# A change to a kernel

A Trainium2 kernel in raw Bass. Each change is traced through the code before it is run; then its result is given, and at the end why.

## The inputs

From the reference program:

~~~python
D_MODEL = 1024
BATCH = 1
SEQ = 1024
DEPTH = 2
MEM_LEN = 256
A_HEADS = 8
A_HEAD_DIM = 64
IDX_HEADS = 4
IDX_DIM = 64
TOPK_MAX = 256
B_HEADS = 4
B_QK_DIM = 64
B_V_DIM = 2 * B_QK_DIM
MIX_WIDTH = A_HEADS * A_HEAD_DIM + B_HEADS * B_V_DIM
MEM_HEADS = 4
MEM_HEAD_DIM = D_MODEL // MEM_HEADS
D_FF = 2816
CONV_WIDTH = 3
ROPE_THETA = 500000.0
ROPE_FRACTION = 4
Q_BLOCK = 128
EPS = 1e-6
SPLITS = (A_HEADS * A_HEAD_DIM, A_HEAD_DIM, A_HEAD_DIM,
          IDX_HEADS * IDX_DIM, IDX_DIM, IDX_HEADS,
          2 * B_HEADS * B_QK_DIM, 2 * B_HEADS * B_QK_DIM, B_HEADS * B_V_DIM)
IN_WIDTH = sum(SPLITS)
kernel_name = 'hybrid_dsa_diffattn_convglu_trunk'
_drawn_inputs = setup_inputs
def setup_inputs(seed: int = 0) -> dict:
    key = jax.random.key(seed)
    ks = jax.random.split(key, 24)
    f32 = jnp.float32
    def nrm(k, shape, scale):
        return jax.random.normal(k, shape, f32) * scale
    def gain(k, shape):
        return 1.0 + 0.02 * jax.random.normal(k, shape, f32)
    offset = jax.random.randint(ks[2], (BATCH, 1), 0, 1024, dtype=jnp.int32)
    positions = offset + jnp.arange(SEQ, dtype=jnp.int32)[None, :]
    return {
        'x': nrm(ks[0], (BATCH, SEQ, D_MODEL), 1.0),
        'mem': nrm(ks[1], (BATCH, MEM_LEN, D_MODEL), 1.0),
        'positions': positions,
        'mix_norm_g': gain(ks[3], (DEPTH, D_MODEL)),
        'w_in': nrm(ks[4], (DEPTH, D_MODEL, IN_WIDTH), D_MODEL ** -0.5),
        'lambda_q1': nrm(ks[5], (DEPTH, B_QK_DIM), 0.1),
        'lambda_k1': nrm(ks[6], (DEPTH, B_QK_DIM), 0.1),
        'lambda_q2': nrm(ks[7], (DEPTH, B_QK_DIM), 0.1),
        'lambda_k2': nrm(ks[8], (DEPTH, B_QK_DIM), 0.1),
        'diff_norm_g': gain(ks[9], (DEPTH, B_V_DIM)),
        'w_out': nrm(ks[10], (DEPTH, MIX_WIDTH, D_MODEL), MIX_WIDTH ** -0.5),
        'mem_attn_norm_g': gain(ks[11], (DEPTH, D_MODEL)),
        'mem_norm_g': gain(ks[12], (DEPTH, D_MODEL)),
        'w_q_mem': nrm(ks[13], (DEPTH, D_MODEL, D_MODEL), D_MODEL ** -0.5),
        'w_kv_mem': nrm(ks[14], (DEPTH, D_MODEL, 2 * D_MODEL), D_MODEL ** -0.5),
        'w_o_mem': nrm(ks[15], (DEPTH, D_MODEL, D_MODEL), D_MODEL ** -0.5),
        'ffn_norm_g': gain(ks[16], (DEPTH, D_MODEL)),
        'w_gate_up': nrm(ks[17], (DEPTH, D_MODEL, 2 * D_FF), D_MODEL ** -0.5),
        'conv_w': nrm(ks[18], (DEPTH, CONV_WIDTH, D_FF), CONV_WIDTH ** -0.5),
        'conv_b': nrm(ks[19], (DEPTH, D_FF), 0.02),
        'w_down': nrm(ks[20], (DEPTH, D_FF, D_MODEL), D_FF ** -0.5),
        'final_norm_g': gain(ks[21], (D_MODEL,)),
    }
def setup_inputs(seed=0):
    import zlib
    import numpy as np
    out = dict(_drawn_inputs(seed))
    spreads = {}
    factors = {'diff_norm_g': 3.555,
     'mem_attn_norm_g': 8.0,
     'mem_norm_g': 8.0,
     'ffn_norm_g': 3.036,
     'conv_b': 4.238,
     'final_norm_g': 2.742}
    for name, (base, spread) in spreads.items():
        noise = np.random.default_rng([zlib.crc32(name.encode()), seed]).standard_normal(out[name].shape)
        drawn = base * np.exp(spread * noise) if base else spread * noise
        out[name] = __import__('jax').numpy.asarray(drawn.astype(out[name].dtype))
    for name, factor in factors.items():
        out[name] = (out[name] * factor).astype(out[name].dtype)
    return out
~~~

## The kernel

This version passes the check below. Parts that the changes do not touch are left out, as marked.

~~~python
from contextlib import ExitStack
import math
import numpy as np
import concourse.bass as bass
from concourse import mybir
DEPTH, T, D, MEM, F = 2, 1024, 1024, 256, 2816
P = 128
KC = D // P
NB = T // P
HALF = 512
A_HEADS, DH, I_HEADS, B_HEADS = 8, 64, 4, 4
TOPK = 256
# ... lines 13 to 31 left out
G_CB, G_CW, G_LAM = 33, 33 + NF, 33 + 4 * NF
# ... lines 33 to 176 left out
TAB_STEPS = 12
REFUSED = 16384.0
NORMS = 3
def program(nc, x, mem, pos, cols, gfin, w_in, w_out, w_q, w_kv, w_o, w_gu, w_dn, ident_in, vecs_in, cmask_in, h_spill, qk_spill, v_spill, cs_spill, act_spill, xm_spill, kv_spill, out):
# ... lines 181 to 183 left out
    with ctx:
# ... lines 185 to 189 left out
        AB_W = 18496
# ... lines 191 to 242 left out
        cs_raw = ab("cs_raw", [P, 2, T], start=AB_W - 2 * T)
# ... lines 244 to 278 left out
        ang = ab("ang", [P, T], start=0)
        turns_i = ab("turns_i", [P, T], i32)
        turns = ab("turns", [P, T])
# ... lines 282 to 284 left out
        lam_vec = ab("lam_vec", [P, DEPTH, 4 * DH])
        lam_j = ab("lam_j", [P, 2, DH])
        coff = [CONST]
        def cst(name, shape, dt=f32):
            t = at(name, shape, dt, coff[0])
            coff[0] += (int(np.prod(shape[1:])) * (1 if dt == u8 else 4) + 31) // 32 * 32
            return t
        ident_r, cmask_r = cst("ident_r", [P, P], f32r), cst("cmask_r", [P, P], f32r)
        ident, cmask = ident_r[:, :].bitcast(f32), cmask_r[:, :].bitcast(f32)
        ones = cst("ones", [P, P])
        vecs = cst("vecs", [P, 1])
        gf = cst("gf", [P, KC])
        packs = cst("packs", [P, DEPTH, G_LAM])
        eps = cst("eps", [P, 1])
        lam_s, lam_e, lam = cst("lam_s", [P, 2 * DEPTH]), cst("lam_e", [P, 2 * DEPTH]), cst("lam", [P, DEPTH])
        g_diff = cst("g_diff", [P, DEPTH])
        rcol_l, rcol = cst("rcol_l", [P, NB]), cst("rcol", [P, NB])
        junk = [cst(f"junk{k}", [P, (BY_VEC[-1 - k] + 1) * P], u8) for k in range(2)]
        kept = at("kept", [P, HALF], f32, coff[0])
        above = cst("above", [P, sum(qb + 1 for qb in BY_ACT) * P], u8)
        nsel = len(SEL)
        thr_i = cst("thr_i", [P, nsel], i32)
        nv = len(BY_VEC)
        search_at = TAB + 512
        (probe, base_p, over, need, below, keys_n, refused, fewest) = (
            at(n, [P, nsel], f32, search_at + 32 * k) for k, n in enumerate(("probe", "base_p", "over", "need", "below", "keys_n", "refused", "fewest")))
        (top, below_zero, low_scale, low_bias, low) = (
            at(n, [P, nsel], f32, search_at + 320 + 32 * k) for k, n in enumerate(("top", "below_zero", "low_scale", "low_bias", "low")))
        top_i, low_i, key, flip = (at(n, [P, nsel], i32, search_at + 480 + 32 * k) for k, n in enumerate(("top_i", "low_i", "key", "flip")))
        cnt, ties_ok = cst("cnt", [P, nsel]), cst("ties_ok", [P, nsel])
        nbb, smb = (cst(n, [P, 2, 2]) for n in ("nbb", "smb"))
        rcb = at("rcb", [P, B_HEADS * NB, 2], f32, TAB)
        ratio = cst("ratio", [P, 2])
        ssb, rsb = (at(n, [P, B_HEADS * NB], f32, TAB + 256 + 128 * k) for k, n in enumerate(("ssb", "rsb")))
        mxa, nba, sma, rca = (cst(n, [P, 2, 4]) for n in ("mxa", "nba", "sma", "rca"))
        qs, nqs = cst("qs", [P, NB]), cst("nqs", [P, NB])
        rcol_m, qs_m, nqs_m = (cst(n, [P, NB]) for n in ("rcol_m", "qs_m", "nqs_m"))
        sq_junk = cst("sq_junk", [P, 4, P], u8)
        signs = above[:, :].bitcast(i8)
        mxm, nbm, smm, rcm = mxa, nba, sma, rca
        ssm, sdm, rsm = (cst(n, [P, 2]) for n in ("ssm", "sdm", "rsm"))
        assert base + coff[0] <= nc.sbuf_usable_end, (base + coff[0], nc.sbuf_usable_end)
        thr = thr_i[:, :].bitcast(f32)
        ps = [ctx.enter_context(nc.psum_tensor(f"ps{s}", [P, T], f32)) for s in range(SETS)]
        sems = {}
        def sem(name):
            sems[name] = ctx.enter_context(nc.semaphore(name))
            return sems[name]
        const_dma, ident_dma, pos_dma, const_done, tab_step, out_dma = (
            sem(n) for n in ("const_dma", "ident_dma", "pos_dma", "const_done", "tab_step", "out_dma"))
        x_dma = [sem(f"x_dma{tb}") for tb in range(NB)]
        full = [sem(f"full{s}") for s in range(SETS)]
        drained = [sem(f"drained{s}") for s in range(SETS)]
        w_dma = [sem(f"w_dma{s}") for s in range(2)]
        (hi_done, lo_done, sq_done, acc_done, y_done, xhi_done, xlo_done, pack_dma, spill_dma, mem_dma,
         dve_step, src_done, idx_done, exb_done, xm_done, kvhi_done, kvlo_done, qmhi_done, pthi_done, rcolm_ready, sum_pool, xm_out, ab_ready, rca_ready,
         rstd_ready, exa_done, pa_pool, pa_dve, root_done, lam_step, ms_done, memn_done, out_read, nbm_ready, pm_ready,
         gate_c, conv_done, silu_done, ahi_done, alo_done, rsm_done, sum_done, phi_done, plo_done, product_done, first_kept, second_read, c12_read, c21_read, gate_done, ga_done, xraw_done, xsum_done, up_read, qhi_done, qlo_done, vb_read, v_out, idx_dma, idx_rest, qa_dma, probe_done, count_done, low_done, thr_done, halves_go,
         cs_out, cs_in, rcol_step, rcol_ready, xs_read, scaled) = (sem(n) for n in (
             "hi_done", "lo_done", "sq_done", "acc_done", "y_done", "xhi_done", "xlo_done", "pack_dma", "spill_dma",
             "mem_dma", "dve_step", "src_done", "idx_done",
             "exb_done", "xm_done", "kvhi_done", "kvlo_done", "qmhi_done", "pthi_done", "rcolm_ready", "sum_pool", "xm_out", "ab_ready", "rca_ready", "rstd_ready", "exa_done", "pa_pool", "pa_dve", "root_done", "lam_step", "ms_done",
             "memn_done", "out_read", "nbm_ready", "pm_ready", "gate_c", "conv_done", "silu_done",
             "ahi_done", "alo_done", "rsm_done", "sum_done", "phi_done", "plo_done", "product_done", "first_kept", "second_read", "c12_read", "c21_read", "gate_done", "ga_done", "xraw_done", "xsum_done", "up_read", "qhi_done", "qlo_done", "vb_read", "v_out", "idx_dma", "idx_rest",
             "qa_dma", "probe_done", "count_done", "low_done", "thr_done", "halves_go", "cs_out", "cs_in", "rcol_step", "rcol_ready", "xs_read", "scaled"))
        stack_dma = [sem(f"stack_dma{k}") for k in range(2)]
        v_dma = [sem(f"v_dma{k}") for k in range(2)]
        qa_last = sem("qa_last")
        xm_dma = sem("xm_dma")
        fr_dma = [sem(f"fr_dma{k}") for k in range(2)]
        kv_out = [sem(f"kv_out{k}") for k in range(2)]
        kv_in = [sem(f"kv_in{k}") for k in range(2)]
        hi_out = [sem(f"hi_out{k}") for k in range(2)]
        lo_out = [sem(f"lo_out{k}") for k in range(2)]
        back_dma = [sem(f"back_dma{k}") for k in range(2)]
        gu_dma = [sem(f"gu_dma{k}") for k in range(2)]
        act_out = [sem(f"act_out{k}") for k in range(2)]
        act_in = [sem(f"act_in{k}") for k in range(KC)]
        NR = len(TILES)
        per_layer = {
# ... lines 365 to 374 left out
            xhi_done: 5 * KC + NBL, xlo_done: 4 * KC + NBL, xs_read: KC - 1,
            stack_dma[0]: 16 * 36, stack_dma[1]: 16 * 36, back_dma[0]: 16 * 4, back_dma[1]: 16 * 4}
        per_layer.update({act_in[k]: 16 * len(range(k, NF, KC)) for k in range(KC)})
        X_MIX, X_OUT, X_QM, X_FF = 0, KC, 2 * KC, 3 * KC
        now = {"layer": 0}
        def after(eng, s, n):
            v = now["layer"] * per_layer[s] + n
            if v > 0:
                eng.wait_ge(s, v)
# ... lines 384 to 391 left out
        def wait_unit(eng, g):
            l, n = divmod(g, U)
            kind, i, _, _ = UNITS[n]
            if kind == "vb" and i[1] == 0:
                eng.wait_ge(vb_read, per_layer[vb_read] * l + i[0] + 1)
# ... lines 397 to 487 left out
        def _(sp):
# ... lines 489 to 510 left out
            def load_index():
                after(sp, spill_dma, 16 * KC)
                after(sp, xlo_done, KC)
# ... lines 514 to 681 left out
                    wait_drained(sp, ("VB", 1, 1))
                    sp.dma_start(v_spill[2:4, :, :].rearrange("h p t -> p h t"), vt[:, :, :]).then_inc(v_out, 16)
            now["layer"] = DEPTH - 1
            for tb in range(NB):
                wait_drained(sp, ("Y", tb))
                sp.dma_start(out[0, tb * P:(tb + 1) * P, :], tok_out[:, tb, :]).then_inc(out_dma, 16)
            sp.wait_ge(out_dma, 16 * NB)
        @block.gpsimd
        def _(pool):
            def split_lo(g):
                if g >= DEPTH * U:
                    return
                s, c = g % 2, UNITS[g % U][3]
                if g % U in (DOWN, DOWN + 1):
                    wait_product(pool, NQ - (2 if g % U == DOWN else 1))
                elif g >= 2:
                    wait_unit(pool, g - 2)
                if g % U in POOL_SPLITS:
                    pool.wait_ge(w_dma[s], 16 * (g // 2 + 1))
                    for ks in parts(g % U):
                        w = slice(ks[0] * c, (ks[-1] + 1) * c)
                        nc.gpsimd.tensor_copy(w_hi[s][:, w], raw[s][:, w]).then_inc(hi_done, 1)
                for i, ks in enumerate(parts(g % U)):
                    pool.wait_ge(hi_done, splits(g, i))
                    w = slice(ks[0] * c, (ks[-1] + 1) * c)
                    nc.gpsimd.tensor_tensor(w_lo[s][:, w], raw[s][:, w], w_hi[s][:, w].bitcast(f32), ALU.subtract).then_inc(lo_done, 1)
            def first_sum(q):
                dst, (x0, x1, op) = wait_sum_operands(pool, q), sum_operands(q)
                nc.gpsimd.tensor_tensor(dst, x0, x1, op).then_inc(sum_pool, 1)
            def scale_up(f):
                wait_drained(pool, ("GU", f))
                nc.gpsimd.tensor_tensor(up[:, 0:HALF], up[:, 0:HALF], rstd_f[:, 0:HALF], ALU.mult).then_inc(scaled, 1)
            def gate_up(f):
                after(pool, silu_done, f + 1)
                if f:
                    after(pool, scaled, f)
                    after(pool, c12_read, f)
                else:
                    wait_drained(pool, ("unit", U_AT["up", 0]))
                nc.gpsimd.tensor_tensor(cv[:, f % 2, :], cv[:, f % 2, :], up[:, :], ALU.mult).then_inc(ga_done, 1)
            def normalise_probabilities():
                for v, (qb, g) in enumerate(a_units()):
                    n = (qb + 1) * P
                    for i in range(N_POOL):
                        after(pool, rca_ready, 4 * v + i + 1)
                        nc.gpsimd.tensor_scalar(p_a[:, g, i, 0:n], p_a[:, g, i, 0:n], rca[:, v % 2, i:i + 1], None, ALU.mult).then_inc(pa_pool, 1)
            split_lo(0)
            for l in range(DEPTH):
                now["layer"] = l
                for n in range(1, U + 1):
                    if n == DOWN:
                        first_sum(0)
                        first_sum(1)
                        gate_up(0)
                        for f in range(1, NF - 1):
                            scale_up(f)
                            gate_up(f)
                    split_lo(l * U + n)
                    if n == N_PROJ:
                        normalise_probabilities()
                    if n == DOWN:
                        scale_up(NF - 1)
                    if n == DOWN + 1:
                        gate_up(NF - 1)
        @block.scalar
        def _(act):
            now["layer"] = 0
            A = nc.scalar.activation
            def split_hi(n):
                g = now["layer"] * U + n
                if g >= DEPTH * U:
                    return
                s, c = g % 2, UNITS[g % U][3]
                act.wait_ge(w_dma[s], 16 * (g // 2 + 1))
                if g % U in (DOWN, DOWN + 1):
                    wait_product(act, NQ - (2 if g % U == DOWN else 1))
                elif g >= 2:
                    wait_unit(act, g - 2)
# ... lines 760 to 773 left out
            def root(i):
                job = ("ssq", i)
                wait_full(act, job)
                A(rstds[i][:, :], bank(job)[:, :], ACT.Ln, scale=1.0 / D, bias=eps[:, 0:1]).then_inc(drained_of(job), 1)
                wait_drained(act, job)
                A(rstds[i][:, :], rstds[i][:, :], ACT.Exp, scale=-0.5).then_inc(rstd_ready, 1)
            def root_columns(i):
                job, r = ("ssqc", i), now["layer"] + i // NORMS
                wait_full(act, job)
                A(rcol_l[:, :], bank(job)[:, 0:NB], ACT.Ln, scale=1.0 / D, bias=eps[:, 0:1]).then_inc(drained_of(job), 1)
# ... lines 784 to 789 left out
            def roots_in():
                rows, cols = ("ssq", 0), ("ssqc", 0)
                wait_full(act, rows)
                A(rstd_in[:, :], bank(rows)[:, :], ACT.Ln, scale=1.0 / D, bias=eps[:, 0:1]).then_inc(drained_of(rows), 1)
                wait_full(act, cols)
                A(rcol_l[:, :], bank(cols)[:, 0:NB], ACT.Ln, scale=1.0 / D, bias=eps[:, 0:1]).then_inc(drained_of(cols), 1)
# ... lines 796 to 808 left out
            def evacuate_v(h, qb):
# ... lines 810 to 815 left out
                A(sq_junk[:, u % 4, :], src, ACT.Square, scale=rcb[:, u, 0:1], accum_out=ssb[:, at_col:at_col + 1]).then_inc(drained_of(job), 1)
            rounds = [0]
            def count_above():
                r = rounds[0] = rounds[0] + 1
                after(act, probe_done, r)
                keys = high_keys if r <= 16 else low_keys
                a = 0
                for b, qb in enumerate(BY_ACT):
                    w = (qb + 1) * P
                    A(signs[:, a:a + w], keys(nv + b), ACT.Sign, scale=-1.0, bias=probe[:, nv + b:nv + b + 1],
                      accum_out=below[:, nv + b:nv + b + 1]).then_inc(count_done, 1)
                    a += w
                if r == 16:
                    lower_halves()
            def lower_halves():
                act.wait_ge(halves_go, now["layer"] + 1)
                act.wait_ge(cs_out, 16)
                for b, qb in reversed(list(enumerate(SEL))):
                    w = (qb + 1) * P
                    half = score[:, SO[qb]:SO[qb] + w].bitcast(u16).rearrange("p (n h) -> p n h", h=2)[:, :, 0]
                    A(low_keys(b), half, ACT.Identity, scale=low_scale[:, b:b + 1], bias=low_bias[:, b:b + 1]).then_inc(low_done, 1)
            act.dma_start(ident_f[:, :], ident_in).then_inc(ident_dma, 16)
            act.dma_start(vecs[:, :], vecs_in).then_inc(pos_dma, 16)
            act.dma_start(pos_i[:, :], pos).then_inc(pos_dma, 16)
            act.dma_start(packs[:, :, :], cols[:, :, 0:G_LAM].rearrange("l p c -> p l c")).then_inc(pack_dma, 16)
            act.dma_start(cmask_f[:, :], cmask_in).then_inc(const_dma, 16)
            act.dma_start(gf[:, :], gfin).then_inc(const_dma, 16)
            act.dma_start(lam_vec[:, :, :], cols[:, :, G_LAM:G_W].rearrange("l p c -> p l c")).then_inc(const_dma, 16)
            for tb in range(NB):
                job = ("X", tb)
                wait_full(act, job)
                A(h_t[:, :, tb * P:(tb + 1) * P], bank(job)[:, :].rearrange("p (k t) -> p k t", t=P), ACT.Copy).then_inc(drained_of(job), 1)
            for tb in range(NB - SETS, NB):
                wait_drained(act, ("X", tb))
            act.wait_ge(pack_dma, 16)
            for k in range(KC):
# ... lines 852 to 857 stand in the diff
                now["layer"] = l
                pack = packs[:, l, :]
                rounds[0] = 0
# ... lines 861 to 869 stand in the diff
                    act.dma_start(cs_spill[:, :, :], cs_raw[:, :, :]).then_inc(cs_out, 16)
                    act.dma_start(mem_tok[:, :, :], mem[0, :, :].rearrange("(b p) d -> p b d", p=P)).then_inc(mem_dma, 16)
                def memory_scales():
                    act.wait_ge(mem_dma, 16)
                    for b in range(2):
                        A(xm_st[0][:, b, :], mem_tok[:, b, :], ACT.Square, accum_out=ssm[:, b:b + 1]).then_inc(ms_done, 1)
                    act.wait_ge(ms_done, 2)
                    A(sdm[:, :], ssm[:, :], ACT.Ln, scale=1.0 / D, bias=eps[:, 0:1]).then_inc(ms_done, 1)
                    act.wait_ge(ms_done, 3)
                    A(rsm[:, :], sdm[:, :], ACT.Exp, scale=-0.5).then_inc(ms_done, 1)
                def high_part(r):
                    n, slot = TILES[r], r % 2
                    rows = rows_of(r)
                    if UNITS[n][0] in FROM_PSUM:
                        wait_full(act, ("unit", n))
                        src = bank(("unit", n))
                    else:
                        after(act, src_done, r + 1)
                        src = source(r)
                    after(act, qlo_done, r - 1)
                    after(act, hi_out[slot], 16 * (r // 2))
                    A(t_hi[slot][rows, :], src[rows, :], ACT.Copy).then_inc(qhi_done, 1)
                def index_relus(blocks, c):
                    for qb in blocks:
                        w = (qb + 1) * P
                        for h in range(I_HEADS):
                            job = ("I", qb, h)
                            wait_full(act, job)
                            after(act, idx_done, c - 1 if c >= 2 else 0)
                            A(relu_b[:, c % 2, 0:w], bank(job)[:, 0:w], ACT.Relu, scale=DH ** -0.5 * I_HEADS ** -0.5).then_inc(drained_of(job), 1)
                            c += 1
                    return c
                def values(p):
                    dst = (v_pair, vt)[p]
                    after(act, idx_done, len(SEL) * I_HEADS)
                    after(act, qlo_done, section_tiles(U_AT["rb", 1]))
# ... lines 906 to 936 left out
                for ev in b_events()[:-B_LATE]:
                    if ev[0] == "S" and ev[3] == 1:
                        h, qb = ev[1], ev[2]
                        u, n = STEP_AT[h, qb], (qb + 1) * P
                        for c in range(2):
                            wait_drained(act, ("S", h, qb, c))
                            A(exps(2 * u + c)[:, 0:n], exps(2 * u + c)[:, 0:n], ACT.Exp, scale=-1.0, bias=nbb[:, u % 2, c:c + 1],
                              accum_out=smb[:, u % 2, c:c + 1]).then_inc(exb_done, 1)
# ... lines 945 to 950 left out
                def root_heads():
                    for step in STEPS[-4:]:
                        wait_drained(act, ("V", *step))
                    A(ssb[:, :], ssb[:, :], ACT.Sqrt, scale=1.0 / P, bias=eps[:, 0:1]).then_inc(root_done, 1)
                units = a_units()
                for ev in a_events():
                    v = units.index((ev[1], ev[2])) if ev[0] in ("SA", "TA") else None
                    if ev[0] == "SA":
# ... lines 959 to 961 left out
                        A(p_a[:, g, i, 0:n], p_a[:, g, i, 0:n], ACT.Exp, scale=-1.0, bias=nba[:, v % 2, i:i + 1],
                          accum_out=sma[:, v % 2, i:i + 1]).then_inc(exa_done, 1)
# ... lines 964 to 980 left out
                                A(xs_hi[:, k, :], mixed[:, k, :], ACT.Copy).then_inc(xhi_done, 1)
                wait_drained(act, ("VA", 0))
                for k in OUT_ORDER[3:]:
                    A(xs_hi[:, k, :], mixed[:, k, :], ACT.Copy).then_inc(xhi_done, 1)
                split_hi(U_AT["out", 1])
                for n, k in enumerate(OUT_ORDER):
                    after(act, xlo_done, KC + n + 1)
                    after(act, back_dma[n % 2], 16 * (n // 2))
                    act.dma_start(h_t[:, k, :], h_spill[k, :, :]).then_inc(back_dma[n % 2], 16)
                for k in range(2):
                    after(act, kv_out[k], 16 * KC)
                for i in range(2):
                    act.dma_start(kv_raw[:, i, :, :], kv_spill[KC * i:KC * (i + 1), :, :].rearrange("f p c -> p f c")).then_inc(kv_in[i], 16)
                for m in range(KC):
                    if m:
                        split_hi(U_AT["out", m] + 1)
                    if m in (3, 4):
                        after(act, kv_in[m - 3], 16)
                        for k in (0, 4):
                            A((km_hi, vm_hi)[m - 3][:, k:k + 4, :], kv_raw[:, m - 3, k:k + 4, :], ACT.Copy).then_inc(kvhi_done, 1)
                    if m >= 2:
                        for k in range(0 if m == 2 else m - 1, m):
                            wait_drained(act, ("unit", U_AT["out", k]))
                            square(NORMS * l + 1, k)
                for k in range(KC - 1):
                    after(act, out_read, k + 1)
                    gained(l, G_MQ, k)
                wait_full(act, ("unit", U_AT["out", KC - 1]))
                wait_drained(act, ("unit", U_AT["out", KC - 1]))
                gained(l, G_MQ, KC - 1)
                square(NORMS * l + 1, KC - 1)
                def mem_exps(h):
                    if h >= 2:
                        wait_full(act, ("TM", h - 2, 1))
                    for c in range(2):
                        job = ("SM", h, c)
                        after(act, nbm_ready, 2 * h + c + 1)
                        for i in range(4):
                            ins = A(pm_at(h, c)[:, i, :], bank(job)[:, i * MEM:(i + 1) * MEM], ACT.Exp, scale=qs_m[:, 4 * c + i:4 * c + i + 1],
                                    bias=nbm[:, c, i:i + 1], accum_out=smm[:, c, i:i + 1])
                        ins.then_inc(drained_of(job), 1)
                for kind, i in MEMORY:
                    if kind == "qm":
                        split_hi(U_AT["qm", i] + 1)
                        wait_full(act, ("unit", U_AT["qm", i]))
                        if i >= 4:
                            wait_full(act, ("SM", (i - 4) // 2, 1))
                        A(q_hi[:, i % 4, :], bank(("unit", U_AT["qm", i]))[:, :], ACT.Copy).then_inc(qmhi_done, 1)
                    elif kind == "ssqc":
                        root_columns(i)
                    elif kind == "SM":
                        mem_exps(i)
                    elif kind == "TM":
                        if i >= 2:
                            wait_full(act, ("VM", i - 2, 1))
                        for b in range(2):
                            wait_full(act, ("TM", i, b))
                            A(ptm(i, b)[0], bank(("TM", i, b))[:, :], ACT.Copy).then_inc(pthi_done, 1)
                    else:
                        for d in range(2):
                            wait_full(act, ("VM", i, d))
                            A(xs_hi[:, 2 * i + d, :], bank(("VM", i, d))[:, :], ACT.Copy).then_inc(xhi_done, 1)
                def raw_parts(blocks):
                    for b in blocks:
                        kind, k = b
                        if b not in RAW_FIRST:
                            continue
                        if kind == "X1":
                            after(act, up_read, k + 1)
                        kk, half = (4 + k, 1) if kind == "X3" else (k, 0)
                        A(block_at(2, b), h_quarter(kk, half), ACT.Copy,
                          scale=packs[:, l, G_FF + kk:G_FF + kk + 1]).then_inc(xraw_done, 1)
                def high_blocks(blocks):
                    for b in blocks:
                        kind, k = b
                        after(act, xsum_done, SUM_FIRST.index(b) + 1)
                        src, at = block_at(2, b), {"X6": G_FF + k, "X7": G_FF + 4 + k}.get(kind)
                        if at is None:
# ... lines 1059 to 1077 left out
                def gate_conv(f):
# ... lines 1079 to 1081 left out
                    A(cv[:, f % 2, :], gs[:, 2:T + 2], ACT.Identity, scale=pack[:, G_CW + 2 * NF + f:G_CW + 2 * NF + f + 1],
                      bias=pack[:, G_CB + f:G_CB + f + 1]).then_inc(gate_c, 1)
# ... lines 1084 to 1136 left out
                for g, ng in enumerate(FG):
                    for m in range(KC):
# ... lines 1139 to 1144 left out
                        if m == 0 and l + 1 < DEPTH:
                            act.wait_ge(cs_out, 16)
                            after(act, alo_done, NF)
                            act.dma_start(cs_raw[:, :, :], cs_spill[:, :, :]).then_inc(cs_in, 16)
# ... lines 1149 to 1158 left out
        def _(dve):
# ... lines 1160 to 1162 left out
            def link(ins):
                step[0] += 1
                ins.then_inc(dve_step, 1)
                dve.wait_ge(dve_step, step[0])
                return step[0]
# ... lines 1168 to 1176 left out
            def gained_low(l, at, hi_at, k):
                dve.wait_ge(xhi_done, l * per_layer[xhi_done] + hi_at + k + 1)
                V.scalar_tensor_tensor(xs_lo[:, k, :], h_t[:, k, :], packs[:, l, at + k:at + k + 1], xs_hi[:, k, :].bitcast(f32),
                                       ALU.mult, ALU.subtract).then_inc(xlo_done, 1)
# ... lines 1181 to 1194 left out
            def prepare(n):
                kinds = [UNITS[TILES[r]][0] for r in TILES_OF[n]]
                if kinds in (["ra"] * 2, ["rb"] * 2):
                    rotate(kinds[0], *((cos_t, sin_t) if kinds[0] == "ra" else (cs_raw[:, 0, :], cs_raw[:, 1, :])))
# ... lines 1199 to 1224 left out
            def tab(ins):
                tw[0] += 1
                ins.then_inc(tab_step, 1)
                dve.wait_ge(tab_step, tw[0])
# ... lines 1229 to 1231 left out
            tab(V.tensor_copy(turns[:, :], pos_i[:, :]))
            tab(V.tensor_scalar(ang[:, :], turns[:, :], vecs[:, 0:1], None, ALU.mult))
            tab(V.tensor_scalar(turns_i[:, :], ang[:, :], 1.0 / (2 * math.pi), None, ALU.mult))
            tab(V.tensor_copy(turns[:, :], turns_i[:, :]))
            c1, c2 = 6.28125, 0.0019350051879882812
            c3 = 2 * math.pi - c1 - c2
            for c in (c1, c2, c3):
                tab(V.scalar_tensor_tensor(ang[:, :], turns[:, :], -c, ang[:, :], ALU.mult, ALU.add))
            tab(V.tensor_scalar(ang[:, :], ang[:, :], 3.1415925, -3.1415925, ALU.min, ALU.max))
            tab(V.tensor_scalar(neg_ang[:, :], ang[:, :], -1.0, None, ALU.mult))
            tab(V.tensor_tensor(turns[:, :], ang[:, :], neg_ang[:, :], ALU.max))
            tab(V.tensor_scalar(turns[:, :], turns[:, :], -1.0, math.pi / 2, ALU.mult, ALU.add))
            tab(V.tensor_scalar(turns[:, :], turns[:, :], math.pi / 2, -math.pi / 2, ALU.min, ALU.max))
            assert tw[0] == TAB_STEPS
            dve.wait_ge(const_dma, 48)
            V.tensor_copy(cmask_r[:, :], cmask_f[:, :]).then_inc(const_done, 1)
            for l in range(DEPTH):
                for i in range(2):
                    a, c = 2 * DH * i, 2 * l + i
                    V.tensor_tensor_reduce(out=lam_j[:, i, :], in0=lam_vec[:, l, a:a + DH], in1=lam_vec[:, l, a + DH:a + 2 * DH], scale=1.0,
                                           scalar=0.0, op0=ALU.mult, op1=ALU.add, accum_out=lam_s[:, c:c + 1]).then_inc(lam_step, 1)
# ... lines 1253 to 1259 left out
            for l in range(DEPTH):
                init = 0.8 - 0.6 * math.exp(-0.3 * l)
                lam_l = lam[:, l:l + 1]
                link(V.tensor_tensor(lam_l, lam_e[:, 2 * l + 1:2 * l + 2], lam_e[:, 2 * l:2 * l + 1], ALU.subtract))
                link(V.tensor_scalar(lam_l, lam_l, -init, None, ALU.add))
                mark(V.tensor_scalar(g_diff[:, l:l + 1], packs[:, l, G_DIFF:G_DIFF + 1], 1.0 - init, None, ALU.mult))
            for l in range(DEPTH):
# ... lines 1267 to 1269 left out
                if l == 0:
                    dve.wait_ge(tab_step, TAB_STEPS + 2)
# ... lines 1272 to 1274 left out
                mark(V.tensor_tensor(cos_t[:, :], cs_raw[:, 0, :], rstd_in[:, :], ALU.mult))
                link(V.tensor_tensor(sin_t[:, :], cs_raw[:, 1, :], rstd_in[:, :], ALU.mult))
# ... lines 1277 to 1280 left out
                def first_masks():
                    link(V.memset(score[:, 0:SO[SEL[0]]], 0.0))
# ... lines 1283 to 1296 left out
                def count(b):
# ... lines 1298 to 1301 left out
                    m = mark(V.tensor_scalar(junk[(nv - 1 - b) % 2][:, 0:w], keys(b), probe[:, b:b + 1], None, ALU.is_lt,
                                             ALU.add, accum_out=below[:, b:b + 1]))
                    at["count"] = at.get("count", [m])[-1:] + [m]
                def next_probes():
# ... lines 1306 to 1309 left out
                    link(V.tensor_tensor(over[:, :], below[:, :], need[:, :], ALU.is_gt))
# ... lines 1311 to 1317 left out
                def upper_found():
                    dve.wait_ge(dve_step, at["probe"])
                    link(V.tensor_scalar(top[:, :], probe[:, :], 0.5, None, ALU.add))
                    at["probe"] = link(V.tensor_scalar(below_zero[:, :], top[:, :], 0.0, None, ALU.is_lt))
                    mark(V.tensor_scalar(low_scale[:, :], below_zero[:, :], -2.0, 1.0, ALU.mult, ALU.add))
                    link(V.tensor_scalar(low_bias[:, :], below_zero[:, :], 65535.0, None, ALU.mult))
                    dve.sem_inc(halves_go, 1)
                    dve.wait_ge(dve_step, at["fewest"])
                    link(V.tensor_tensor(need[:, :], need[:, :], fewest[:, :], ALU.subtract))
                    link(V.scalar_tensor_tensor(need[:, :], need[:, :], -REFUSED, keys_n[:, :], ALU.add, ALU.add))
# ... lines 1328 to 1344 left out
                def threshold():
                    dve.wait_ge(dve_step, at["probe"])
                    mark(V.tensor_scalar(low[:, :], probe[:, :], 0.5, None, ALU.add))
                    link(V.tensor_copy(top_i[:, :], top[:, :]))
                    link(V.tensor_copy(low_i[:, :], low[:, :]))
                    link(V.scalar_tensor_tensor(key[:, :], top_i[:, :], 16, low_i[:, :], ALU.logical_shift_left, ALU.bitwise_or))
                    link(V.tensor_scalar(flip[:, :], key[:, :], 31, 0x7FFFFFFF, ALU.arith_shift_right, ALU.bitwise_and))
                    link(V.tensor_tensor(thr_i[:, :], key[:, :], flip[:, :], ALU.bitwise_xor))
# ... lines 1353 to 1356 left out
                def keys_of(qb):
# ... lines 1358 to 1361 left out
                    link(V.tensor_scalar(high_keys(SEL.index(qb)), upper, 0.0, 32767.0, ALU.is_lt, ALU.mult))
# ... lines 1363 to 1421 left out
                def selection(b, part):
# ... lines 1423 to 1427 left out
                    if part == 0:
                        mark(V.tensor_scalar(tie[:, 0:n], s, t, None, ALU.is_equal))
                        link(V.tensor_scalar(flag[:, 0:n], s, t, None, ALU.is_gt, ALU.add, accum_out=cnt[:, b:b + 1]))
# ... lines 1431 to 1447 left out
                for u in range(B_HEADS * NB + 1):
# ... lines 1449 to 1453 left out
                    if u < B_HEADS * NB:
                        h, qb = STEPS[u]
                        n = (qb + 1) * P
                        for c in range(2):
                            job = ("S", h, qb, c)
                            wait_full(dve, job)
                            V.tensor_scalar(exps(2 * u + c)[:, 0:n], bank(job)[:, 0:n], nqs[:, qb:qb + 1], None, ALU.mult, ALU.min,
                                            accum_out=nbb[:, u % 2, c:c + 1]).then_inc(drained_of(job), 1)
                    if u:
# ... lines 1463 to 1465 left out
                        link(V.reciprocal(rcb[:, u - 1, :], smb[:, k, :]))
                        link(V.scalar_tensor_tensor(ratio[:, k:k + 1], smb[:, k, 0:1], lam[:, l:l + 1], rcb[:, u - 1, 1:2], ALU.mult, ALU.mult))
# ... lines 1468 to 1481 left out
                def normalise(v, i):
# ... lines 1483 to 1487 left out
                    V.reciprocal(rca[:, v % 2, i:i + 1], sma[:, v % 2, i:i + 1]).then_inc(rca_ready, 1)
                def scale_probabilities(v, i):
# ... lines 1490 to 1492 left out
                    V.tensor_scalar(p_a[:, g, i, 0:n], p_a[:, g, i, 0:n], rca[:, v % 2, i:i + 1], None, ALU.mult).then_inc(pa_dve, 1)
                def scale_head(h):
                    if h == 0:
                        after(dve, root_done, 1)
                        link(V.reciprocal(rsb[:, :], ssb[:, :]))
# ... lines 1498 to 1500 left out
                for ev in a_events():
                    v = units.index((ev[1], ev[2])) if ev[0] in ("SA", "TA") else None
                    if ev[0] == "SA":
# ... lines 1504 to 1510 left out
                        V.tensor_tensor_reduce(out=p_a[:, g, i, 0:n], in0=bank(ev)[:, 0:n], in1=score[:, SO[qb]:SO[qb] + n],
                                               scale=nqs[:, qb:qb + 1], scalar=3.0e38, op0=ALU.add, op1=ALU.min,
                                               accum_out=nba[:, v % 2, i:i + 1]).then_inc(drained_of(ev), 1)
# ... lines 1514 to 1534 left out
                    if ev == ("SA",) + units[-1] + (3,):
                        normalise(*prev)
                        scale_probabilities(*prev)
                        prev = None
                wait_full(dve, a_transposes(*units[-1])[-1])
                for n, k in enumerate(OUT_ORDER):
                    after(dve, xhi_done, KC + n + 1)
                    V.tensor_tensor(xs_lo[:, k, :], mixed[:, k, :], xs_hi[:, k, :].bitcast(f32), ALU.subtract).then_inc(xlo_done, 1)
                def residual(n, m):
                    job = ("unit", n)
                    wait_full(dve, job)
                    V.tensor_tensor(h_t[:, m, :], h_t[:, m, :], bank(job)[:, :], ALU.add).then_inc(drained_of(job), 1)
                for m in range(KC - 1):
                    after(dve, back_dma[OUT_ORDER.index(m) % 2], 16 * (OUT_ORDER.index(m) // 2 + 1))
                    residual(U_AT["out", m], m)
                    if m >= 3:
                        add_square(NORMS * l + 1, m - 2)
                    if m in (4, 5):
                        for i, k in enumerate((0, 4)):
                            after(dve, kvhi_done, 2 * (m - 4) + i + 1)
                            V.tensor_tensor((km_lo, vm_lo)[m - 4][:, k:k + 4, :], kv_raw[:, m - 4, k:k + 4, :],
                                            (km_hi, vm_hi)[m - 4][:, k:k + 4, :].bitcast(f32), ALU.subtract).then_inc(kvlo_done, 1)
                for k in (KC - 3, KC - 2):
                    add_square(NORMS * l + 1, k)
                for k in range(KC - 1):
                    gained_low(l, G_MQ, 2 * KC, k)
                after(dve, back_dma[OUT_ORDER.index(KC - 1) % 2], 16 * (OUT_ORDER.index(KC - 1) // 2 + 1))
                residual(U_AT["out", KC - 1], KC - 1)
                gained_low(l, G_MQ, 2 * KC, KC - 1)
                add_square(NORMS * l + 1, KC - 1)
                def mem_max(h):
                    for c in range(2):
                        job = ("SM", h, c)
                        wait_full(dve, job)
                        link(V.reduce_max(mxm[:, c, :], bank(job)[:, :].rearrange("p (q k) -> p q k", k=MEM), AX.X))
                        V.tensor_tensor(nbm[:, c, :], mxm[:, c, :], nqs_m[:, 4 * c:4 * c + 4], ALU.mult).then_inc(nbm_ready, 1)
                def mem_normalise(h):
                    for c in range(2):
                        wait_drained(dve, ("SM", h, c))
                        link(V.reciprocal(rcm[:, c, :], smm[:, c, :]))
                        V.tensor_tensor(pm_at(h, c)[:, :, :], pm_at(h, c)[:, :, :], rcm[:, c, :].unsqueeze(2).to_broadcast([P, 4, MEM]),
                                        ALU.mult).then_inc(pm_ready, 1)
                for kind, i in MEMORY:
                    if kind == "qm":
                        job = ("unit", U_AT["qm", i])
                        after(dve, qmhi_done, i + 1)
                        V.tensor_tensor(q_lo[:, i % 4, :], bank(job)[:, :], q_hi[:, i % 4, :].bitcast(f32), ALU.subtract).then_inc(drained_of(job), 1)
                        if i in (3, 5):
                            mem_normalise(i // 2 - 1 if i == 3 else 1)
                    elif kind == "ssqc":
                        after(dve, rcolm_ready, 1)
                        mark(V.tensor_scalar(qs_m[:, :], rcol_m[:, :], 1.0 / 16.0, None, ALU.mult))
# ... lines 1587 to 1605 stand in the diff
                        if b not in SUM_FIRST:
                            continue
                        dst = block_at(2, b)
                        if b in RAW_FIRST:
                            after(dve, xraw_done, RAW_FIRST.index(b) + 1)
                            kk, half, op = {"X1": (4 + k, 1, ALU.add), "X3": (k, 1, ALU.subtract), "X4": (4 + k, 0, ALU.subtract)}[kind]
                            ins = V.scalar_tensor_tensor(dst, h_quarter(kk, half), packs[:, l, G_FF + kk:G_FF + kk + 1], dst, ALU.mult, op)
                        else:
                            if kind == "X7":
                                if k < 3:
                                    after(dve, up_read, 4 + k + 1)
                                else:
                                    wait_full(dve, ("unit", U_AT["up", 0]))
                            kk = k if kind == "X6" else 4 + k
                            ins = V.tensor_tensor(dst, h_quarter(kk, 0), h_quarter(kk, 1), ALU.add)
                        ins.then_inc(xsum_done, 1)
                def low_blocks(blocks):
                    for b in blocks:
                        kind, k = b
                        after(dve, xhi_done, 4 * KC + blocks_until(b))
                        hi, src = block_at(0, b).bitcast(f32), block_at(2, b)
                        at = {"X6": G_FF + k, "X7": G_FF + 4 + k}.get(kind)
                        if at is None:
                            ins = V.tensor_tensor(block_at(1, b), src, hi, ALU.subtract)
                        else:
                            ins = V.scalar_tensor_tensor(block_at(1, b), src, packs[:, l, at:at + 1], hi, ALU.mult, ALU.subtract)
                        ins.then_inc(xlo_done, 1)
                def product_sum(q):
                    if q % NPR not in SUMS or q >= NQ:
                        return
                    dst, (x0, x1, op) = wait_sum_operands(dve, q), sum_operands(q)
                    V.tensor_tensor(dst, x0, x1, op).then_inc(sum_done, 1)
                def product_lo(q):
                    if q >= NQ:
                        return
                    hi, lo = product_weights(q)
# ... lines 1642 to 1673 left out
                link(V.memset(gs[:, 0:2], 0.0))
# ... lines 1675 to 1690 left out
                for f in range(1, NF):
                    gu, guc = ("GU", f), ("GUc", f)
                    for i in range(NPR):
# ... lines 1694 to 1706 left out
                        elif i == 5:
                            wait_drained(dve, guc)
                            g_ = gs[:, 2 + HALF:2 + T]
                            link(V.tensor_tensor(g_, bank(gu)[:, a_half], kept[:, :], ALU.add))
# ... lines 1711 to 1754 left out
        def _(pe):
# ... lines 1756 to 1843 left out
            for l in range(DEPTH):
# ... lines 1845 to 1848 left out
                project(0, ready=lambda k: after(pe, xlo_done, X_MIX + k + 1))
# ... lines 1850 to 1952 left out
                for m in range(KC):
                    project(U_AT["out", m], ready=(lambda k: after(pe, xlo_done, KC + k + 1)) if m == 0 else None, order=OUT_ORDER if m == 0 else None,
# ... lines 1955 to 1970 left out
                for kind, i in MEMORY:
                    if kind == "qm":
                        project(U_AT["qm", i], ready=(lambda k: after(pe, xlo_done, X_QM + k + 1)) if i == 0 else None)
# ... lines 1974 to 2002 left out
                project(U_AT["gate", 0], ready=lambda k: after(pe, xlo_done, X_FF + N_EARLY + k + 1))
                ssq(2)
                project(U_AT["up", 0], chunk_read=up_read)
                for f in range(1, NF):
                    pair = claim(("GU", f))
                    for i, (kind, to) in enumerate(PRODUCTS):
# ... lines 2009 to 2017 left out
                        for k in range(KC // 2):
                            if f == 1 and kind[0] == "X":
                                after(pe, xlo_done, X_FF + blocks_until((kind, k)))
# ... lines 2021 to 2084 left out
~~~

## The check

Each version is built for the chip and then run in the instruction-level simulator with its race detector on. The run must end, and the outputs must be finite and agree with the reference within bounds. A version can fail by a data race, a semaphore race, a deadlock, NaN or inf, wrong values, a read of memory that it has not written, or a refusal by the build. The simulator fills memory that was never written with NaN and refuses most reads of bytes that still belong to an earlier tile.

## Change 1, to the kernel above

~~~diff
--- before.py
+++ after.py
@@ -718,6 +718,7 @@
                     after(pool, c12_read, f)
                 else:
                     wait_drained(pool, ("unit", U_AT["up", 0]))
+                    after(pool, xlo_done, per_layer[xlo_done])
                 nc.gpsimd.tensor_tensor(cv[:, f % 2, :], cv[:, f % 2, :], up[:, :], ALU.mult).then_inc(ga_done, 1)
             def normalise_probabilities():
                 for v, (qb, g) in enumerate(a_units()):
@@ -852,6 +853,9 @@
                 gained(0, G_MIX, k)
                 if k == 2:
                     split_hi(0)
+            act.wait_ge(tab_step, TAB_STEPS)
+            A(cs_raw[:, 1, :], ang[:, :], ACT.Sin).then_inc(tab_step, 1)
+            A(cs_raw[:, 0, :], turns[:, :], ACT.Sin).then_inc(tab_step, 1)
             for k in range(KC):
                 square(0, k)
             for l in range(DEPTH):
@@ -861,9 +865,6 @@
                 split_hi(1)
                 roots_in()
                 if l == 0:
-                    act.wait_ge(tab_step, TAB_STEPS)
-                    A(cs_raw[:, 1, :], ang[:, :], ACT.Sin).then_inc(tab_step, 1)
-                    A(cs_raw[:, 0, :], turns[:, :], ACT.Sin).then_inc(tab_step, 1)
                     act.wait_ge(lam_step, 2 * DEPTH)
                     A(lam_e[:, :], lam_s[:, :], ACT.Exp).then_inc(lam_step, 1)
                     act.wait_ge(tab_step, TAB_STEPS + 2)
@@ -1587,19 +1588,21 @@
                         link(V.tensor_scalar(nqs_m[:, :], rcol_m[:, :], -1.0 / 16.0, None, ALU.mult))
                     elif kind == "SM":
                         mem_max(i)
+                        if i == 3:
+                            mem_normalise(2)
                     elif kind == "TM":
                         for b in range(2):
                             after(dve, pthi_done, 2 * i + b + 1)
                             hi, lo = ptm(i, b)
                             V.tensor_tensor(lo, bank(("TM", i, b))[:, :], hi.bitcast(f32), ALU.subtract).then_inc(drained_of(("TM", i, b)), 1)
                     else:
+                        if i == 1:
+                            mem_normalise(3)
                         for d in range(2):
                             job = ("VM", i, d)
                             after(dve, xhi_done, 3 * KC + 2 * i + d + 1)
                             V.tensor_tensor(xs_lo[:, 2 * i + d, :], bank(job)[:, :], xs_hi[:, 2 * i + d, :].bitcast(f32),
                                             ALU.subtract).then_inc(drained_of(job), 1)
-                        if i < 2:
-                            mem_normalise(i + 2)
                 def sum_blocks(blocks):
                     for b in blocks:
                         kind, k = b
~~~

### Trace

1. The diff by hunk.
 - Pool, `gate_up(0)`: adds `after(pool, xlo_done, per_layer[xlo_done])` before the multiply on `cv[:, 0, :]` and `up`.
 - ACT, before the first squares: adds `act.wait_ge(tab_step, TAB_STEPS)` and the two `ACT.Sin` calls that write `cs_raw[:, 1, :]` and `cs_raw[:, 0, :]`.
 - ACT, `l == 0` block: removes the same three lines.
 - DVE, `SM` branch: adds `mem_normalise(2)` after `mem_max(3)`.
 - DVE, `VM` branch: adds `mem_normalise(3)` before the `VM` 1 subtractions and removes `mem_normalise(i + 2)` after the subtractions for i = 0 and 1. Touched: `smm`, `rcm`, `pm_at`, `pm_ready`, `dve_step`.

2. The Pool wait. `after` computes `layer * per_layer + n`. With KC = 8, `per_layer[xlo_done]` is 4 * 8 + NBL, so layer 0 waits for 32 + NBL and layer 1 for 64 + 2 * NBL. Is the count reachable? The increments are 8 for `X_MIX`, 8 for `mixed`, 8 for `X_QM`, 8 for `VM` and NBL for the blocks, which is exactly that number. Could a block's low part need `ga_done` of f = 0? `low_blocks` waits only on `xhi_done`, and `first_sum(0)` and `first_sum(1)` stand before the new wait. The call order of `high_blocks` and `low_blocks` against the `ga_done` readers is left out. No cycle shows in the printed lines.

3. The moved Sin calls. Their inputs `ang` and `turns` are finished by the twelfth `tab`, each of which increments `tab_step` and waits. ACT waits for 12, then brings the count to 14.
 Can the two increments disturb a DVE wait? DVE's own waits are for 1 to 12 and are all past when ACT adds; the next one is `dve.wait_ge(tab_step, TAB_STEPS + 2)`, which needs both. No ambiguity arises.

4. Can ACT now hang before the squares? The printed table steps read `pos_i` and `vecs`, whose DMAs ACT issued earlier on its own queue, and wait on no square. Lines 1229 to 1231 are left out. The `lam_step` wait still stands after `roots_in`, and DVE reaches the lambda products after the table without needing ACT's roots in the printed lines.

5. Does the earlier write of `cs_raw` meet other users of its words? It occupies columns 16448 to 18495 of the AB space. The X input transposes are complete, because ACT drained each X bank by its own copies and waited for the last SETS. `square`'s destination is left out, so nothing more can be said there. The spill DMA is still behind `act.wait_ge(tab_step, TAB_STEPS + 2)`.

6. The memory softmax in its storage. `smm` is `sma`, shape [P, 2, 4], indexed by the half c alone: `accum_out=smm[:, c, i:i + 1]`. There is no head index. `mem_exps(h)` writes `smm[:, c, :]` for every head, and `mem_normalise(h)` reads it with `V.reciprocal(rcm[:, c, :], smm[:, c, :])`. The read for head h must therefore end before the exponentials of head h + 1 start.

7. What orders that read in the earlier version? The ACT write for head h waits on `after(act, nbm_ready, 2 * h + c + 1)`, and DVE's `mem_max(h)` supplies it. A `mem_normalise(h - 1)` placed before `mem_max(h)` on DVE is covered: its reciprocal is linked, so it has completed before the later `nbm_ready` increment. The `qm` branch calls `mem_normalise(0)` at i = 3 and `mem_normalise(1)` at i = 5, the latter for a head whose exponentials are drained. Head 2 was normalised in the `VM` 0 branch.
 The `MEMORY` list is left out. The earlier placement could only be ordered if `VM` 0 stands before `SM` 3, since otherwise head 3 could overwrite the sums of head 2 in that version too.

8. Head 3 in the new code, layer 0. DVE runs `mem_max(3)`:
 - c = 0: waits for bank `("SM", 3, 0)`, reduces, writes `nbm[:, 0, :]`, and `nbm_ready` becomes 7.
 - c = 1: waits for `("SM", 3, 1)`, reduces, and `nbm_ready` becomes 8.
 - Only then does `mem_normalise(2)` begin: `wait_drained(dve, ("SM", 2, 0))`, then the reciprocal of `smm[:, 0, :]`.
 ACT in `mem_exps(3)` waits on `wait_full(act, ("TM", 1, 1))` and on `nbm_ready` 2 * 3 + 0 + 1 = 7. At 7 it starts four `Exp` calls with `accum_out=smm[:, 0, i:i + 1]`.

9. Does another wait hold ACT until head 2's sums have been read? The `TM` 1 wait needs the transposes of head 1, whose `pm_ready` increments came from `mem_normalise(1)`. It says nothing of head 2. `nbm_ready` 7 precedes the reciprocal on DVE. `pm_ready` for head 2 follows the reciprocal, and `mem_exps(3)` does not wait on it. If PE instead issued `TM` 2 before `SM` 3, the new placement would form a cycle, but no printed line gives that order.
 The architecture page of the Trainium skill states that engines run in parallel and synchronise only through semaphores, so DVE's read and ACT's write of the same words are unordered.

10. Is the other half any better? For c = 1, ACT waits for 8, which is also reached before DVE's `smm[:, 1, :]` read. Both halves conflict, in each layer. In the likely timing, ACT's accumulations start while DVE is still reducing the second bank, so head 2 could also be divided by head 3's sums. The conflict itself needs no particular timing.

11. The `mem_normalise(3)` move. It now runs before the `VM` 1 subtractions. It waits only for the `("SM", 3, c)` drains, and `smm` has no later head in this layer. The `VM` 1 subtractions use banks and `xs_hi`, not `smm` or `rcm`. This half of the hunk closes.

12. Weighing. The Pool wait and the Sin move show no fault in the printed lines. The first fault met should be the one in layer 0's memory attention: the read of `smm[:, c, :]` for head 2 and ACT's write for head 3 have no ordering path, because `nbm_ready` is raised before the read. It stands on every schedule where the run gets that far, so a data race is expected, with wrong sums or a cycle through an unseen PE order as lesser alternatives.

Verdict before the run: it fails with a data race (chance of passing: 5 in 100).

### Result

The version failed with a data race.

~~~text
RaceCondition: Single-core race (core 0)
READ(sma_184) without proper synchronization with prior op WRITE(sma_184) which is Activation instruction #583, but this READ is only synchronized with Activation instructions through #582.
Prior Instruction I-3697 : ACT Activation wait:S[nbm_ready]>=7 out=[dt.float32@pm_odd0_112_set:[[1024, 128], [1, 256]], dt.float32@sma_184_set:[[8, 128], [1, 1]]] in=[dt.float32@ps2_set:[[1024, 128], [1, 256]], dt.float32@nba_183_set:[[8, 128], [1, 1]], dt.float32@qs_m_189_set:[[8, 128], [1, 1]], 0] func=ActivationFunctionType.Exp 
Current Instruction I-8673 : DVE Reciprocal wait:S[drained0]>=90 out=[dt.float32@rca_185_set:[[8, 128], [1, 4]]] in=[dt.float32@sma_184_set:[[8, 128], [1, 4]]]  update:S[dve_step]++1
~~~

## Trying a fix

Steps 8 to 10 found it. I-3697, with `nbm_ready` >= 7 and `sma_184`, is head 3's c = 0 exponential, ACT #583; I-8673 is head 2's reciprocal, ordered only through #582. The read must precede `nbm_ready` 7, so `mem_normalise(2)` belongs before `mem_max(3)`.

~~~diff
--- before.py
+++ after.py
@@ -1588,7 +1588,7 @@
                         link(V.tensor_scalar(nqs_m[:, :], rcol_m[:, :], -1.0 / 16.0, None, ALU.mult))
                     elif kind == "SM":
-                        mem_max(i)
                         if i == 3:
                             mem_normalise(2)
+                        mem_max(i)
                     elif kind == "TM":
                         for b in range(2):
~~~

Each linked reciprocal of head 2 now completes before `mem_max(3)` raises `nbm_ready` to 7 and 8, so both halves of `smm` are ordered. No count changes. Head 2's drains need only `mem_max(2)` and the `TM` 0 transposes, which precede, so no cycle is expected. The remaining risk is a later fault hidden by the first, above all around the Pool wait on `xlo_done`, whose neighbours are left out. A pass is likely. Chance of passing: 85 in 100.

The patched version deadlocked.

~~~text
DeadlockException: Deadlock detected!
simulate(): machine quiescent with 10 timeline(s) still parked — deadlock:
  Core 0: DVE waits for PL, PL waits for DVE.
  Core 0: DVE is stuck at I-8871 (TensorTensor, kernel.py:1707): ga_done (Sem174) is 0 and must be >= 1. PL I-1782 (TensorTensor, kernel.py:722) would add 1, but PL is stuck at it; 43 more instructions would add to it.
  Core 0: PL is stuck at I-1782 (TensorTensor, kernel.py:722): xlo_done (Sem130) is 49 and must be >= 52. DVE I-8880 (TensorScalarPtr, kernel.py:1634) would add 1, but comes 5 instructions after I-8871, where DVE is stuck; 54 more instructions would add to it.
  Core 0: SP is stuck at I-614 (DMACopy, kernel.py:581): ga_done (Sem174) is 0 and must be >= 1. PL I-1782 (TensorTensor, kernel.py:722) would add 1, but PL is stuck at it; 43 more instructions would add to it.
[cut]
~~~

### A second try, on top of the first

The first fault is gone; the run now reaches layer 0's feed-forward part and a second fault that it hid. The Pool wait that change 1 added in `gate_up(0)` asks for `per_layer[xlo_done]`, 4 * 8 + NBL, printed as 52, so NBL is 20. The count stands at 49. DVE I-8880, the `low_blocks` `scalar_tensor_tensor`, would make it 50, but DVE is stuck five instructions earlier at I-8871, which needs `ga_done` 1. Only Pool I-1782, behind the new wait, raises that: a cycle that step 2 left open. SP I-614 waits on the same count; the rest of the message is cut. The repair must let Pool raise `ga_done` before the last three low parts. Waiting for 49 would fit only today's block order; the kernel above passed without any such wait, so the line goes.

~~~diff
--- before.py
+++ after.py
@@ -719,5 +719,4 @@
                 else:
                     wait_drained(pool, ("unit", U_AT["up", 0]))
-                    after(pool, xlo_done, per_layer[xlo_done])
                 nc.gpsimd.tensor_tensor(cv[:, f % 2, :], cv[:, f % 2, :], up[:, :], ALU.mult).then_inc(ga_done, 1)
             def normalise_probabilities():
~~~

Pool's first multiply again waits only for `silu_done` and the drained `up` bank, as in the passing kernel, so it can raise `ga_done` and free DVE and SP. No semaphore total changes. The moved Sin calls touch neither `cv` nor `up`, and the run already passed them and the moved normalisations in layer 0. What remains is a fault in layer 1 or in the values, which seems unlikely. Chance of passing: 93 in 100.

The patched version passed the check.

The pass confirms both patches together in the simulator; the patched version was not run on a chip. The shared sums are now ordered and the cycle is cut, so both faults are cured. Given up are the placement of `mem_normalise(2)` behind `mem_max(3)` and the added Pool wait. "Only Pool I-1782" is too narrow: the message lists 43 more adders, likely the later `gate_up` calls. That `TM` 0 "precede" rests on the left-out `MEMORY` list, and that the moved Sin calls touch neither `cv` nor `up` rests on left-out storage.

## Why change 1 failed

The deciding rule comes from the code: a rewrite of shared words by another engine must wait for at least one signal that follows the last read of the old value. Before the change the linked reciprocal of head 2 likely stood ahead of the `nbm_ready` increments of head 3, which protected the shared `smm`; the order of `MEMORY` is left out.

The second fault has its own rule: a wait for a semaphore's whole total can be met only if none of the counted increments depends on a signal that the waiter has yet to give. Before the change Pool's first multiply had no such wait, so DVE could go on to its last low parts.

A chip could be harmed by the first fault too: the Trainium skill's architecture page says engines run in parallel and that unsynchronised access to the same memory is a real hazard. Head 2 could be divided by head 3's sums. This was not run on a chip.

The trace in hindsight. The forecast before the run was right. Step 8 decided it by placing `nbm_ready` 7 and 8 before the reciprocal, and step 9 found no other wait.

Step 2 is false in "8 for `VM`": the `VM` subtractions increment `drained_of(job)`, not `xlo_done`. Eight each for `X_MIX`, `mixed` and `X_QM` make 24, so 28 of the 52 are left, likely all low parts of the feed-forward input: the NBL = 20 blocks and eight more. Its reachable total did not make the wait safe: a cycle ran through DVE's wait on `ga_done`, in lines that are left out. Step 12 therefore cleared the Pool wait too early.

Step 3 is too strong in "are all past when ACT adds": ACT is ordered after DVE's twelfth increment, not after DVE's own wait for 12. The two adds are safe there all the same, because they come after all twelve increments that this wait counts.

Steps 2, 4, 5, 7 and 9 leaned on left-out lines. The first run settles step 9's possible cycle, because DVE's reciprocal for head 2 was reached after head 3's exponential had run. The pass clears the Sin move in the simulator, as part of the whole; the patched version drops the Pool wait.

To carry over. When a reader of a shared buffer moves past other work on its engine, check whether a semaphore raised by that work already lets another engine rewrite the buffer, and whether the buffer's index distinguishes the two uses. When a wait for a full count is added, check that no counted increment depends on what the waiter does next.
